# A change to a kernel

A Trainium2 kernel in raw Bass. Each change is traced through the code before it is run; then its result is given, and at the end why.

## The inputs

From the reference program:

~~~python
D_MODEL = 1024
BATCH = 1
SEQ = 512
DEPTH = 1
DEC_BATCH = 1
DEC_SEQ = 1024
PAST_LEN = 128
MIX_DIM = D_MODEL
POOL_WINDOWS = (2, 4, 8, 16)
N_POOL_GROUPS = len(POOL_WINDOWS)
POOL_DIM = MIX_DIM // 2
POOL_GROUP_DIM = POOL_DIM // N_POOL_GROUPS
N_HEADS = 8
QK_NOPE_DIM = 64
QK_ROPE_DIM = 32
V_HEAD_DIM = 64
ATTN_DIM = N_HEADS * V_HEAD_DIM
Q_LORA_RANK = 384
KV_LORA_RANK = 256
ROPE_THETA = 10000.0
Q_BLOCK = 128
IN_PROJ_DIM = POOL_DIM + Q_LORA_RANK + KV_LORA_RANK + QK_ROPE_DIM
N_EXPERTS = 16
CAPACITY_FACTOR = 2
FFN_HIDDEN = 512
LN_EPS = 1e-5
RMS_EPS = 1e-6
DEEPNORM_ALPHA = (2.0 * DEPTH) ** 0.25
DEEPNORM_BETA = (8.0 * DEPTH) ** -0.25
kernel_name = "hybrid_pool_mla_expert_choice_encoder"
_drawn_inputs = setup_inputs
def setup_inputs(seed: int = 0) -> dict:
    key = jax.random.key(seed)
    ks = jax.random.split(key, 24)
    f32 = jnp.float32
    L = DEPTH
    def nrm(k, shape, scale):
        return jax.random.normal(k, shape, f32) * scale
    return {
        "x_prompt": jax.random.normal(ks[0], (BATCH, SEQ, D_MODEL), f32),
        "x_sample": jax.random.normal(ks[1], (DEC_BATCH, DEC_SEQ, D_MODEL), f32),
        "ln_in_g": 1.0 + nrm(ks[2], (D_MODEL,), 0.02),
        "ln_in_b": nrm(ks[3], (D_MODEL,), 0.02),
        "w_in": nrm(ks[4], (L, D_MODEL, IN_PROJ_DIM), D_MODEL ** -0.5),
        "w_pool": nrm(ks[5], (L, N_POOL_GROUPS, POOL_GROUP_DIM, POOL_GROUP_DIM), POOL_GROUP_DIM ** -0.5),
        "pool_scale": 1.0 + nrm(ks[6], (L, POOL_DIM), 0.1),
        "q_norm_g": 1.0 + nrm(ks[7], (L, Q_LORA_RANK), 0.02),
        "w_uq": nrm(ks[8], (L, Q_LORA_RANK, N_HEADS * (QK_NOPE_DIM + QK_ROPE_DIM)), Q_LORA_RANK ** -0.5),
        "kv_norm_g": 1.0 + nrm(ks[9], (L, KV_LORA_RANK), 0.02),
        "w_ukv": nrm(ks[10], (L, KV_LORA_RANK, N_HEADS * (QK_NOPE_DIM + V_HEAD_DIM)), KV_LORA_RANK ** -0.5),
        "w_o": nrm(ks[11], (L, MIX_DIM, D_MODEL), MIX_DIM ** -0.5 * DEEPNORM_BETA),
        "ln1_g": 1.0 + nrm(ks[12], (L, D_MODEL), 0.02),
        "ln1_b": nrm(ks[13], (L, D_MODEL), 0.02),
        "w_router": nrm(ks[14], (L, D_MODEL, N_EXPERTS), D_MODEL ** -0.5),
        "w_gate": nrm(ks[15], (L, N_EXPERTS, D_MODEL, FFN_HIDDEN), D_MODEL ** -0.5),
        "w_up": nrm(ks[16], (L, N_EXPERTS, D_MODEL, FFN_HIDDEN), D_MODEL ** -0.5),
        "w_down": nrm(ks[17], (L, N_EXPERTS, FFN_HIDDEN, D_MODEL), FFN_HIDDEN ** -0.5 * DEEPNORM_BETA),
        "ln2_g": 1.0 + nrm(ks[18], (L, D_MODEL), 0.02),
        "ln2_b": nrm(ks[19], (L, D_MODEL), 0.02),
    }
def setup_inputs(seed=0):
    import zlib
    import numpy as np
    out = dict(_drawn_inputs(seed))
    spreads = {}
    factors = {'ln_in_b': 2.879,
     'q_norm_g': 8.0,
     'kv_norm_g': 8.0,
     'ln2_g': 24.351,
     'ln2_b': 23.88,
     'pool_scale': 4.472,
     'ln1_g': 2.677,
     'ln1_b': 3.73}
    for name, (base, spread) in spreads.items():
        noise = np.random.default_rng([zlib.crc32(name.encode()), seed]).standard_normal(out[name].shape)
        drawn = base * np.exp(spread * noise) if base else spread * noise
        out[name] = __import__('jax').numpy.asarray(drawn.astype(out[name].dtype))
    for name, factor in factors.items():
        out[name] = (out[name] * factor).astype(out[name].dtype)
    return out
~~~

## The kernel

This version passes the check below. Parts that the changes do not touch are left out, as marked.

~~~python
from contextlib import ExitStack
import concourse.bass as bass
from concourse import mybir
import numpy as np
F32, F32R, U32, I32 = mybir.dt.float32, mybir.dt.float32r, mybir.dt.uint32, mybir.dt.int32
ALU, ACT, AX = mybir.AluOpType, mybir.ActivationFunctionType, mybir.AxisListType
P = 128
D = 1024
S_SAMPLE, S_PROMPT = 1024, 512
T = S_SAMPLE + S_PROMPT
N_TILES = T // P
SAMPLE_TILES = S_SAMPLE // P
# ... lines 13 to 18 left out
N_EXPERTS, FFN = 16, 512
CAP_SAMPLE, CAP_PROMPT = 2 * S_SAMPLE // N_EXPERTS, 2 * S_PROMPT // N_EXPERTS
# ... lines 21 to 23 left out
KD = D // P
# ... lines 25 to 28 left out
    def sb(self, name, shape, dt=F32):
        return self.ctx.enter_context(self.nc.sbuf_tensor(name, shape, dt))
    def ps(self, name, shape=(P, 512)):
        return self.ctx.enter_context(self.nc.psum_tensor(name, list(shape), F32))
    def sem(self, name):
        self.sems.append(self.ctx.enter_context(self.nc.semaphore(name)))
        return self.sems[-1]
# ... lines 36 to 38 left out
    for n, after in zip(numbers, numbers[1:] + [None]):
# ... lines 40 to 48 left out
def f32(ap):
    return ap.bitcast(F32)
def phase_project(nc, ident, dram, late, handed):
    with ExitStack() as ctx:
# ... lines 53 to 103 left out
        filled = m.sem("a_filled")
# ... lines 105 to 184 left out
        def _(pool):
# ... lines 186 to 197 left out
            def latent_rms(j, s):
                pool.wait_ge(sq_done, 2 * (2 * j + s + 1))
                pool.tensor_tensor(rms[:, s, :], mean_sq[:, s, :], eps[:, 1:3], ALU.add).then_inc(rms_eps, 1)
                pool.wait_ge(rms_eps, 2 * j + s + 1)
                pool.tensor_tensor(rms[:, s, :], rms[:, s, :], half_neg[:, :], ALU.pow).then_inc(rms_done, 1)
            pool.wait_ge(filled, 4)
# ... lines 204 to 291 left out
        def _(dve):
# ... lines 293 to 302 left out
            def normalise(j, s):
# ... lines 304 to 307 left out
                nc.vector.tensor_scalar(x0[:, s, :], x_in[:, s, :], moments[:, s, 0:1], rstd[:, s:s + 1],
                                        ALU.subtract, ALU.mult).then_inc(x_centred, 1)
                dve.wait_ge(x_centred, 2 * j + s + 1)
                nc.vector.tensor_tensor(x0[:, s, :], x0[:, s, :], ln_g[:, :], ALU.mult).then_inc(x_scaled, 1)
            def rest_x0T(j, s, slot):
                for h in range(2):
                    dve.wait_ge(tr_hi_done, 2 * (2 * j + s) + h + 1)
                    hi = x0T_hi[slot][:, 4 * h:4 * h + 4, s * P:(s + 1) * P]
# ... lines 316 to 318 left out
            def scale_latents(j, s, position):
                dve.wait_ge(rms_done, 2 * j + s + 1)
                t = 2 * j + s
                nc.vector.tensor_scalar(lat[:, s, 0:Q_RANK], ps_lat[0][:, 0:Q_RANK], rms[:, s, 0:1], None,
                                        ALU.mult).then_inc(lat_scaled, 1)
                nc.vector.tensor_scalar(lat[:, s, Q_RANK:], ps_lat[1][:, 0:KV_RANK], rms[:, s, 1:2], None,
                                        ALU.mult).then_inc(lat_scaled, 1)
# ... lines 326 to 328 left out
                nc.vector.tensor_tensor(kr_cos[:, s, :], raw, cos, ALU.mult).then_inc(kr_products, 1)
                nc.vector.tensor_tensor(kr_sin[:, s, :], raw, sin, ALU.mult).then_inc(kr_products, 1)
# ... lines 331 to 333 left out
                for h in range(2):
                    a = kr_cos[:, s:s + 1, h * half:(h + 1) * half].to_broadcast([P, 2, half])
                    b = kr_sin[:, s:s + 1, (1 - h) * half:(2 - h) * half].to_broadcast([P, 2, half])
                    nc.vector.tensor_tensor(both[:, :, h * half:(h + 1) * half], a, b, ALU.add).then_inc(lat_scaled, 1)
            def scale_latT(j, s):
# ... lines 339 to 341 left out
                nc.vector.tensor_tensor(qT[:, :, s * P:(s + 1) * P], ps_qr[:, 0:Q_RANK].rearrange("p (k t) -> p k t", t=P),
                                        q_g[:, :].unsqueeze(2).to_broadcast([P, QT_, P]), ALU.mult).then_inc(latT_scaled, 1)
                nc.vector.tensor_tensor(kvT[:, :, s * P:(s + 1) * P], ps_kv[:, 0:KV_RANK].rearrange("p (k t) -> p k t", t=P),
                                        kv_g[:, :].unsqueeze(2).to_broadcast([P, KVT_, P]), ALU.mult).then_inc(latT_scaled, 1)
# ... lines 346 to 360 left out
            dve.wait_ge(filled, 4)
# ... lines 362 to 499 left out
def phase_attention(nc, ident, dram, late, handed):
    with ExitStack() as ctx:
# ... lines 502 to 579 left out
        def _(sp):
            v_rows = dram["v"].rearrange("(t p) c -> p t c", p=P)
            def load_v(column, head):
                sp.dma_start(f32(v_parts[:, :, head, :, :].rearrange("p t a v -> p t (a v)")),
                             v_rows[:, :, bass.ds(column, 2 * V_DIM)]).then_inc(v_loaded[head], 16)
# ... lines 585 to 628 left out
        def _(pool):
# ... lines 630 to 633 left out
            for start, n in ((0, S_SAMPLE), (S_SAMPLE, S_PROMPT)):
# ... lines 635 to 639 left out
                for g, window in enumerate(POOL_WINDOWS):
# ... lines 641 to 648 left out
                    src, dst, other = u_in, sum_a, sum_b
                    pool.tensor_tensor(dst[:, 1:width], u_in[:, 0:width - 1], u_in[:, 1:width], ALU.add).then_inc(window_step, 1)
                    steps += 1
                    reach, size = 1, 2
                    while size < window:
                        src, dst, other = dst, other, dst
                        half = size // 2
                        lo, hi = reach + half, width - (reach - 1) - half
                        pool.wait_ge(window_step, steps)
                        pool.tensor_tensor(dst[:, lo:hi], src[:, lo - half:hi - half], src[:, lo + half:hi + half], ALU.add).then_inc(window_step, 1)
# ... lines 659 to 662 left out
                    pool.tensor_tensor(dst[:, body], dst[:, body], inv_count[:, 0:n], ALU.mult).then_inc(window_step, 1)
# ... lines 664 to 749 left out
        def _(dve):
            def widen_weights(i):
# ... lines 752 to 754 left out
                for dst, src, size in ((0, NOPE, ROPE), (ROPE, NOPE + half, half), (ROPE + half, NOPE, half), (2 * ROPE, 0, NOPE)):
                    nc.vector.tensor_copy(wq_wide[:, :, :, dst:dst + size], wq_raw[:, :, :, src:src + size]).then_inc(wq_widened, 1)
# ... lines 757 to 769 left out
            def rotate(i, b):
# ... lines 771 to 774 left out
                nc.vector.tensor_tensor(q_work[:, :], ps_q[:, :], q_table[:, position:position + BLK], ALU.mult).then_inc(q_rotated, 1)
# ... lines 776 to 778 left out
            def maximum(i, n):
# ... lines 780 to 782 left out
                nc.vector.tensor_reduce(neg_max[:, n % 2, 0:count], ps_s[n % 2][:, :].rearrange("p (x c) -> p x c", x=count),
                                        op=ALU.max, axis=AX.X, negate=True).then_inc(max_done, 1)
# ... lines 785 to 795 left out
            def divide(i, unit):
# ... lines 797 to 802 left out
                nc.vector.tensor_tensor(o_out[:, b % 2, o_cols(unit)], ps_unit[unit][0:V_DIM, :], o_low[:, unit % 2, :], ALU.add).then_inc(o_added, 1)
# ... lines 804 to 852 left out
        def _(pe):
# ... lines 854 to 923 left out
            def step(i, last=False):
# ... lines 925 to 943 left out
                nc.tensor.transpose(ps_q[inv_as_rows], inv_sum[:, :, :].rearrange("p h t -> p (h t)"), ident[:, :]).then_inc(inv_turned, 1)
# ... lines 945 to 958 left out
class AttentionStart:
# ... lines 960 to 962 left out
    def load_weights(self, nc, sp, dram, q_column, head):
        w_q = dram["w_uq"].rearrange("(t p) (h c) -> p t (h c)", p=P, c=QK)
        w_k = dram["w_ukv"].rearrange("(t p) (h c) -> t p h c", p=P, c=NOPE + V_DIM)
        sp.dma_start(self.wq_raw[:, :, :, :].rearrange("p t h c -> p t (h c)"),
                     w_q[:, :, bass.ds(q_column, 2 * QK)]).then_inc(self.wq_loaded, 16)
        for k in range(KVT_):
            sp.dma_start(self.wk_raw[:, k, :, :], w_k[k][:, bass.ds(head, 2), 0:NOPE]).then_inc(self.wk_loaded, 16)
class ExpertWeights:
# ... lines 971 to 974 left out
        self.dram = dram
        self.raw = m.sb("w_raw", [P, self.N_CHUNKS, self.CHUNK])
        self.hi = [m.sb(f"w_hi{c}", [P, self.CHUNK], F32R) for c in range(self.EARLY)]
# ... lines 978 to 980 left out
    def load(self, sp, e, c):
        if c in self.DOWN:
            rows = slice((c - 4) * 2 * P, (c - 3) * 2 * P)
            src = self.dram["w_down"][bass.ds(e, 1), rows, :].rearrange("e (k p) d -> p (e k) d", p=P)
            dst = self.raw[:, c, :].rearrange("p (k d) -> p k d", d=D)
        else:
            w = self.dram["w_gate" if c in self.GATE else "w_up"]
            cols = slice(c // 2 * self.HALF, (c // 2 + 1) * self.HALF)
            src = w[bass.ds(e, 1), :, cols].rearrange("e (k p) f -> p (e k) f", p=P)
            dst = self.raw[:, c, :].rearrange("p (k f) -> p k f", f=self.HALF)
        sp.dma_start(dst, src).then_inc(self.loaded[c], 16)
def phase_mix(nc, ident, dram, route, experts, late, first_rows):
    with ExitStack() as ctx:
        m = Scope(nc, ctx)
        w_raw = experts.raw[:, :, :].rearrange("p c (h d) -> p (c h) d", d=D)
        w_hi = [experts.hi[k // 2][:, k % 2 * D:(k % 2 + 1) * D] for k in range(KD)]
        w_lo = [experts.lo[k // 2][:, k % 2 * D:(k % 2 + 1) * D] for k in range(KD)]
        w_pool, pool_scale = m.sb("w_pool", [P, 4, P]), m.sb("pool_scale_all", [P, 4, P])
        d = m.sb("d", [P, 2, 4, P])
        mix_raw, inv_rows = m.sb("mix_raw", [P, 2, 4, P]), m.sb("inv_rows", [P, 2, 4, P])
        mix_hi, mix_lo = m.sb("mix_hi", [P, 2, KD, P], F32R), m.sb("mix_lo", [P, 2, KD, P], F32R)
# ... lines 1002 to 1007 stand in the diff
        logitsT, neg_max, e_logits = m.sb("logitsT", [N_EXPERTS, P]), m.sb("router_neg_max", [P, 1]), m.sb("e_logits", [P, N_EXPERTS])
        e_sum, e_inv = m.sb("e_sum", [P, 1]), m.sb("e_inv", [P, 1])
        quarter = lambda x: slice(32 * x, 32 * x + N_EXPERTS)
        SAMPLE_LISTS, PROMPT_LISTS, ALL_LISTS = slice(0, 32 + N_EXPERTS), slice(64, 96 + N_EXPERTS), slice(0, 96 + N_EXPERTS)
# ... lines 1012 to 1015 left out
        value, index = m.sb("topk_value", [P, CAP_SAMPLE + CAP_PROMPT]), m.sb("topk_index", [P, CAP_SAMPLE + CAP_PROMPT], U32)
        lists = m.sb("topk_lists", [P, 2, P])
        turned_second = m.sb("topk_turned_second", [P, 2, 2, N_EXPERTS])
        first_wins, token_f = m.sb("topk_first_wins", [P, 2, N_EXPERTS]), m.sb("topk_token_f", [P, 2, N_EXPERTS])
        ps_mix = [m.ps(f"ps_mix{s}", (P, D)) for s in range(2)]
        ps_t = [m.ps(f"ps_x1T{s}") for s in range(2)]
        ps_r, ps_a = m.ps("ps_router"), m.ps("ps_affinity")
        consts_loaded, ln_loaded, filled = m.sem("c_consts_loaded"), m.sem("c_ln_loaded"), m.sem("c_filled")
# ... lines 1024 to 1035 left out
        acc_done = m.sem("c_acc_done")
        x1_stored, acc_stored = [m.sem(f"c_x1_stored{s}") for s in range(2)], [m.sem(f"c_acc_stored{s}") for s in range(2)]
        t_done, t_copied, logits_done, logits_copied, logits_turned = (m.sem("c_" + x) for x in ("t_done", "t_copied", "logits_done", "logits_copied", "logits_turned"))
# ... lines 1039 to 1045 stand in the diff
        JOIN = sum(a + b for a, b in EARLY_TOPK.values())
        PROMPT_FIRST = 8 * JOIN
        TOPK_STEPS = 3 * (JOIN + PROMPT_ROUNDS) - 1 + 8
# ... lines 1049 to 1064 left out
        def _(sp):
            def load_d(s, slot):
                sp.dma_start(d[:, slot, :, :], dram["dT"].rearrange("(k p) t -> p k t", p=P)[:, :, bass.ds(s * P, P)]).then_inc(d_loaded[slot], 16)
# ... lines 1068 to 1077 left out
            def load_x0(s, slot):
                sp.dma_start(x0[:, slot, :], dram["x0"][bass.ds(s * P, P), :]).then_inc(x0_loaded[slot], 16)
# ... lines 1080 to 1094 left out
            def step(s, slot=None):
# ... lines 1096 to 1112 left out
                if has(s, 1):
                    t = s - 1
                    sp.wait_ge(x1_done, s)
                    sp.dma_start(dram["x1"][bass.ds(t * P, P), :], x1[:, 1 - slot, :]).then_inc(x1_stored[1 - slot], 16)
                    sp.wait_ge(acc_done, s)
                    sp.dma_start(dram["acc"][bass.ds(t * P, P), :], acc[:, 1 - slot, :]).then_inc(acc_stored[1 - slot], 16)
            steps(sp, step)
            for s in range(2):
                sp.wait_ge(x1_stored[s], 16 * N_TILES // 2)
                sp.wait_ge(acc_stored[s], 16 * N_TILES // 2)
# ... lines 1123 to 1129 stand in the diff
            pool.memset(left[(JOIN - 1) % 2][:, :], -1.0).then_inc(filled, 1)
            pool.memset(affT[:, :], -1.0).then_inc(filled, 1)
            pool.memset(lists[:, :, :], 0.0).then_inc(filled, 1)
            pool.wait_ge(filled, 6)
            pool.wait_ge(ln_loaded, 48)
            def step(s, slot=None):
                slot = s % 2 if slot is None else slot
                if not has(s, 0):
                    return
                pool.wait_ge(stats_done, s + 1)
                pool.tensor_tensor(rstd[:, slot:slot + 1], moments[:, slot, 1:2], eps[:, :], ALU.add).then_inc(eps_added, 1)
# ... lines 1141 to 1145 left out
                pool.tensor_tensor(x1[:, slot, :], x1[:, slot, :], ln_b[:, :], ALU.add).then_inc(x1_done, 1)
            steps(pool, step)
            for c in range(experts.EARLY - 1):
                pool.wait_ge(experts.hi_done, c + 1)
# ... lines 1150 to 1159 stand in the diff
                act.wait_ge(mix_scaled, s + 1)
                if not isinstance(s, int) or s >= 2:
                    act.wait_ge(wo_done, s - 1)
# ... lines 1163 to 1167 left out
            for n, k in enumerate(K_ORDER):
# ... lines 1169 to 1172 left out
            def step(s, slot=None):
                slot = s % 2 if slot is None else slot
                if has(s, 2):
                    act.wait_ge(logits_done, s - 1)
                    act.activation(logitsT[:, :], ps_r[0:N_EXPERTS, 0:P], ACT.Copy).then_inc(logits_copied, 1)
# ... lines 1178 to 1180 left out
                if has(s, 1):
# ... lines 1182 to 1184 left out
                    act.activation(acc[:, 1 - slot, :], x1[:, 1 - slot, :], ACT.Copy, scale=ALPHA).then_inc(acc_done, 1)
# ... lines 1186 to 1198 left out
            for c in range(experts.EARLY):
                act.wait_ge(experts.loaded[c], 16)
                act.activation(experts.hi[c][:, :], experts.raw[:, c, :], ACT.Copy).then_inc(experts.hi_done, 1)
        @block.vector
        def _(dve):
            def scale_attention(s, slot):
                dve.wait_ge(mix_loaded[slot], 16 * ((s - slot) // 2 + 1) if isinstance(s, int) else 8 * (s - slot) + 16)
                dve.wait_ge(inv_loaded[slot], 32 * ((s - slot) // 2 + 1) if isinstance(s, int) else 16 * (s - slot) + 32)
                nc.vector.tensor_tensor(mix_raw[:, slot, :, :], mix_raw[:, slot, :, :], inv_rows[:, slot, :, :], ALU.mult).then_inc(mix_scaled, 1)
            def rest_attention(s, slot):
                dve.wait_ge(mix_hi_done, s + 1)
                nc.vector.tensor_tensor(mix_lo[:, slot, 4:8, :], mix_raw[:, slot, :, :], f32(mix_hi[:, slot, 4:8, :]),
                                        ALU.subtract).then_inc(mix_lo_done, 1)
            def rest_pool(s, slot):
# ... lines 1213 to 1218 stand in the diff
                dve.wait_ge(w_hi_done, n + 1)
                nc.vector.tensor_tensor(w_lo[k], w_raw[:, n, :], f32(w_hi[k]), ALU.subtract).then_inc(w_lo_done, 1)
                if n == 1:
                    dve.wait_ge(consts_loaded, 32)
                    nc.vector.tensor_tensor(w_pool[:, :, :], w_pool[:, :, :], pool_scale[:, :, :], ALU.mult).then_inc(wp_scaled, 1)
                elif n == 3:
                    rest_pool(0, 0)
            scale_attention(1, 1)
            dve.wait_ge(ln_loaded, 48)
            dve.wait_ge(filled, 6)
            now, buffer, n_steps = affT, 0, 0
            def topk_round(r, rows, size, first=False, replace=(None, None)):
                nonlocal now, buffer, n_steps
                if not first:
                    dve.wait_ge(topk_step, n_steps - 1)
# ... lines 1234 to 1253 left out
            def step(s, slot=None):
# ... lines 1255 to 1259 left out
                if has(s, 2):
                    dve.wait_ge(logits_turned, s - 1)
                    dve.wait_ge(r_exp_done, s - 2)
                    nc.vector.tensor_reduce(neg_max[:, :], ps_a[:, 0:N_EXPERTS], op=ALU.max, axis=AX.X, negate=True).then_inc(r_max_done, 1)
                if has(s, 2):
# ... lines 1265 to 1268 left out
                    nc.vector.tensor_scalar(affinity[:, rows_of(s - 2)], e_logits[:, :], e_inv[:, :], None, ALU.mult).then_inc(r_aff_done, 1)
                if has(s, 0):
# ... lines 1271 to 1276 left out
                    nc.vector.scalar_tensor_tensor(out=x1[:, slot, :], in0=x0[:, slot, :], scalar=ALPHA, in1=ps_mix[slot][:, :],
                                                   op0=ALU.mult, op1=ALU.add).then_inc(summed, 1)
                    dve.wait_ge(summed, s + 1)
                    for h in range(2):
                        nc.vector.bn_stats(stats[:, slot, h, :], x1[:, slot, h * 512:(h + 1) * 512]).then_inc(stats_part, 1)
# ... lines 1282 to 1288 left out
                    nc.vector.tensor_scalar(x1[:, slot, :], x1[:, slot, :], moments[:, slot, 0:1], rstd[:, slot:slot + 1],
                                            ALU.subtract, ALU.mult).then_inc(centred, 1)
                    dve.wait_ge(centred, s + 1)
                    nc.vector.tensor_tensor(x1[:, slot, :], x1[:, slot, :], ln_g[:, :], ALU.mult).then_inc(scaled, 1)
                    if isinstance(s, int) and s == N_TILES - 1:
                        dve.wait_ge(x1_done, s)
                        dve.wait_ge(scaled, s + 1)
                        nc.vector.tensor_tensor(x1[:, slot, :], x1[:, slot, :], ln_b[:, :], ALU.add).then_inc(x1_done, 1)
# ... lines 1297 to 1323 left out
            for x, source in enumerate((index, value)):
                for part in range(4):
# ... lines 1326 to 1336 left out
                    else:
                        nc.vector.tensor_scalar(to, got, float(start), None, ALU.add).then_inc(topk_step, 1)
# ... lines 1339 to 1341 left out
            first, second = (lambda x: by_list(x)[:, :, 0:N_EXPERTS]), (lambda x: by_list(x)[:, :, 32:32 + N_EXPERTS])
            nc.vector.tensor_copy(turned_second[:, :, :, :], ps_r[:, 0:2 * P].rearrange("p (x q c) -> p x q c", x=2, q=2)[:, :, :, 32:32 + N_EXPERTS]).then_inc(merge_step, 1)
            dve.wait_ge(merge_step, 1)
            nc.vector.tensor_tensor(first_wins[:, :, :], first(1), turned_second[:, 1, :, :], ALU.is_ge).then_inc(merge_step, 1)
            nc.vector.tensor_tensor(route["gates"][:, :, :], first(1), turned_second[:, 1, :, :], ALU.max).then_inc(lists_copied, 1)
            nc.vector.tensor_tensor(token_f[:, :, :], first(0), turned_second[:, 0, :, :], ALU.subtract).then_inc(merge_step, 1)
            dve.wait_ge(merge_step, 3)
            nc.vector.tensor_tensor(token_f[:, :, :], token_f[:, :, :], first_wins[:, :, :], ALU.mult).then_inc(merge_step, 1)
            dve.wait_ge(merge_step, 4)
# ... lines 1351 to 1356 stand in the diff
                pe.wait_ge(d_loaded[slot], 16 * ((s - slot) // 2 + 1) if isinstance(s, int) else 8 * (s - slot) + 16)
                for g in range(4):
                    last = nc.tensor.matmul(ps_t[0][:, g * P:(g + 1) * P], w_pool[:, g, :], d[:, slot, g, :], start=True, stop=True)
                last.then_inc(pool_done, 1)
            def output_slices(s, slot, order):
                for n in order:
# ... lines 1363 to 1365 left out
                    for h in range(2):
                        cols = slice(h * 512, (h + 1) * 512)
# ... lines 1368 to 1370 left out
            def step(s, slot=None):
# ... lines 1372 to 1396 left out
                if has(s, 2):
                    nc.tensor.transpose(ps_a[:, 0:N_EXPERTS], logitsT[:, :], ident[0:N_EXPERTS, 0:N_EXPERTS]).then_inc(logits_turned, 1)
# ... lines 1399 to 1402 left out
                if has(s, 1):
                    pe.wait_ge(x1_done, s)
                    for h in range(2):
# ... lines 1406 to 1409 left out
                        for k in range(4):
                            last = nc.tensor.transpose(ps_t[h][:, k * P:(k + 1) * P],
                                                       x1[:, 1 - slot, (4 * h + k) * P:(4 * h + k + 1) * P], ident[:, :])
                        last.then_inc(t_done, 1)
                if has(s, 2):
                    pe.wait_ge(r_aff_done, s - 1)
                    rows = slice(0, rows_of(s - 2).stop)
                    nc.tensor.transpose(ps_a[rows, P:2 * P], affinity[:, rows], ident[:, :]).then_inc(aff_turned, 1)
            steps(pe, step)
            pe.wait_ge(topk_step, TOPK_STEPS)
            for x in range(2):
                last = nc.tensor.transpose(ps_r[:, x * P:(x + 1) * P], lists[:, x, :], ident[:, :])
# ... lines 1422 to 1431 stand in the diff
    def __init__(self, nc, m, dram, experts, g_wide, b_wide, unused):
        self.nc, self.dram = nc, dram
        rows = experts.raw[:, :, :].rearrange("p c (h d) -> p (c h) d", d=D)
        self.rows = [rows[:, t, :] for t in range(N_TILES)]
        self.ln_g, self.ln_b = m.sb("ln2_g_all", [P, D]), m.sb("ln2_b_all", [P, D])
# ... lines 1437 to 1442 left out
        self.loaded_by_experts = [16 * N_EXPERTS if t < again else 0 for t in range(N_TILES)]
        self.stored = m.sem("e_stored")
        (self.consts_loaded, self.filled, self.widened, self.stats_part, self.stats_by_vector, self.stats_by_scalar, self.eps_added,
         self.rstd_done, self.z_done, self.scaled, self.y_by_pool, self.y_by_vector) = (m.sem("e_" + x) for x in (
             "consts_loaded", "filled", "widened", "stats_part", "stats_by_vector", "stats_by_scalar", "eps_added",
# ... lines 1448 to 1468 left out
    def fill(self, pool):
        pool.memset(self.half_neg[:, :], -0.5).then_inc(self.filled, 1)
        pool.memset(self.eps[:, :], LN_EPS).then_inc(self.filled, 1)
    def deviations_and_sum(self, pool):
        def reciprocal_std(pair):
# ... lines 1474 to 1476 left out
            pool.tensor_tensor(self.rstd[:, at], self.moments[:, at, 1], self.eps[:, :], ALU.add).then_inc(self.eps_added, 1)
            pool.wait_ge(self.eps_added, pair + 1)
            pool.tensor_tensor(self.rstd[:, at], self.rstd[:, at], self.half_neg[:, :], ALU.pow).then_inc(self.rstd_done, 1)
        def add_bias(t):
# ... lines 1481 to 1484 left out
            pool.tensor_tensor(y, y, self.ln_b[:, :], ALU.add).then_inc(self.y_by_pool, 1)
        pool.wait_ge(self.filled, 2)
# ... lines 1487 to 1489 left out
        for pair in range(pairs):
# ... lines 1491 to 1494 left out
    def widen(self, act, to, source):
        act.wait_ge(self.consts_loaded, 32)
        act.activation(to[:, :], source[:, :], ACT.Copy).then_inc(self.widened, 1)
    def sums(self, act, t):
# ... lines 1499 to 1501 left out
        act.activation(self.unused[:, :], a, ACT.Copy, scale=1.0 / D, accum_out=self.moments[:, t, 0:1]).then_inc(self.stats_by_scalar, 1)
        act.wait_ge(self.stats_by_scalar, done + 1)
        act.activation(self.minus_mean[:, t:t + 1], self.moments[:, t, 0:1], ACT.Copy, scale=-(D ** -0.5)).then_inc(self.stats_by_scalar, 1)
# ... lines 1505 to 1517 left out
    def statistics_and_product(self, dve):
# ... lines 1519 to 1532 left out
        def product(t):
            self.wait_stats(dve, t)
            nc.vector.scalar_tensor_tensor(out=self.rows[t], in0=self.rows[t], scalar=self.moments[:, t, 0:1],
                                           in1=self.g_wide[:, :], op0=ALU.subtract, op1=ALU.mult).then_inc(self.z_done, 1)
        def finish(t):
# ... lines 1538 to 1542 left out
            nc.vector.scalar_tensor_tensor(out=y, in0=y, scalar=self.rstd[:, t:t + 1], in1=self.b_wide[:, :],
                                           op0=ALU.mult, op1=ALU.add).then_inc(self.y_by_vector, 1)
# ... lines 1545 to 1555 left out
def phase_experts(nc, ident, dram, route, experts, first_rows):
    with ExitStack() as ctx:
        m = Scope(nc, ctx)
        CS, CP = CAP_SAMPLE, CAP_PROMPT
        N = CS + CP
# ... lines 1561 to 1566 left out
        x_rows, x_rows_p = first_rows.sample, first_rows.prompt
        xT = m.sb("xT_hi_lo", [P, KD, 2 * N], F32R)
# ... lines 1569 to 1572 left out
        gather_at = [m.sb(f"gather_at{q}", [P, 1], U32) for q in range(2)]
# ... lines 1574 to 1580 left out
        ps_turn = [ps_x[pair % 2].rearrange("p (k t) -> p k t", t=2 * P) for pair in range(4)]
        hi_done, lo_done = experts.hi_done, experts.lo_done
        first_down_used = m.sem("d_first_down_used")
        gathered = first_rows.gathered
        scattered = [m.sem(f"d_scattered{q}") for q in range(2)]
        index_copied, lists_copied, zeroed, carried = m.sem("d_index_copied"), m.sem("d_lists_copied"), m.sem("d_zeroed"), m.sem("d_carried")
        x_turned, x_hi_done, x_lo_done = m.sem("d_x_turned"), m.sem("d_x_hi_done"), m.sem("d_x_lo_done")
# ... lines 1588 to 1595 left out
        def _(sp):
            for q in range(2):
                sp.wait_ge(gathered[q], 16)
# ... lines 1599 to 1603 left out
            sp.wait_ge(lo_done, N_CHUNKS * N_EXPERTS)
            sp.wait_ge(scattered[0], 16 * N_EXPERTS)
            for t in range(N_TILES):
                if t == SAMPLE_TILES:
                    sp.wait_ge(scattered[1], 16 * N_EXPERTS)
# ... lines 1609 to 1612 left out
        @block.gpsimd
        def _(pool):
            def pool_carrier():
# ... lines 1616 to 1626 stand in the diff
                                        rows[:, :], None, compute_op=ALU.add).then_inc(scattered[q], 16)
            pool.memset(zero[:, :], 0.0).then_inc(zeroed, 1)
            norm.fill(pool)
            pool.wait_ge(zeroed, 1)
            def gather_rows(e, carriers):
                pool.wait_ge(carried, carriers)
                for q in range(2):
                    pool.wait_ge(gathered[q], 16 * e)
                pool_carrier()
                copy_index(e)
                pool.wait_ge(carried, carriers + 1)
# ... lines 1638 to 1645 stand in the diff
                pool.wait_ge(yp_scaled, e)
                for q in range(2):
                    pool.wait_ge(scattered[q], 16 * e)
                pool_carrier()
                for q in range(2):
                    pool.tensor_copy(scatter_at[q][:, :], route["token"][q][:, bass.ds(e, 1)]).then_inc(lists_copied, 1)
                    pool.tensor_copy(gate_now[q][:, :], route["gate"][q][:, bass.ds(e, 1)]).then_inc(lists_copied, 1)
            def scatter_rows(e, carriers):
                pool.wait_ge(carried, carriers)
                pool.wait_ge(lists_copied, 4 * e + 4)
# ... lines 1656 to 1676 left out
        def _(act):
            def split(e, c, reuse=True):
# ... lines 1679 to 1683 left out
                        act.wait_ge(u_done, 4 * (e - 1) + c + 1)
                    else:
                        act.wait_ge(first_down_used if c == DOWN[0] else yp_done, e)
# ... lines 1687 to 1693 stand in the diff
                act.activation(hT[:, f, 0:N], h[:, f % 2, :], ACT.Copy).then_inc(h_hi_done, 1)
            for pair in range(4):
                round_x(0, pair)
            def step(e, first=False, last=False):
                for f in range(FT):
                    act.wait_ge(g_done, 4 * e + f + 1)
                    act.activation(g2[:, f % 2, :], ps_g[:, N:2 * N], ACT.Copy).then_inc(g2_copied, 1)
# ... lines 1701 to 1705 left out
                    act.activation(u2[:, f % 2, :], ps_u[:, N:2 * N], ACT.Copy).then_inc(u2_copied, 1)
                    if last and f == 1:
                        act.wait_ge(x_lo_done, 4 * N_EXPERTS)
# ... lines 1709 to 1714 left out
                if last:
                    act.wait_ge(u_added, 4 * N_EXPERTS)
# ... lines 1717 to 1724 left out
                act.wait_ge(lists_copied, 4 * e + 4)
# ... lines 1726 to 1729 left out
                act.activation(y_p_rest[:, :], ps_yp[CP:2 * CP, :], ACT.Copy, scale=gate_now[1][CP:2 * CP, :]).then_inc(yp_rest_scaled, 1)
            step(0, first=True)
            with act.Fori(1, N_EXPERTS - 1) as e:
                step(e)
            step(N_EXPERTS - 1, last=True)
            act.wait_ge(ys_scaled, N_EXPERTS)
            norm.sums_and_scale(act)
        @block.vector
        def _(dve):
            def split(e, c):
                dve.wait_ge(hi_done, N_CHUNKS * e + c + 1)
# ... lines 1741 to 1748 stand in the diff
                dve.wait_ge(h_hi_done, 4 * e + f + 1)
                for cols, at in ((slice(0, CS), N + CP), (slice(CS, N), N)):
# ... lines 1751 to 1753 left out
            for pair in range(4):
                rest_x(0, pair)
            def step(e, first=False, last=False):
                for f in range(FT):
                    dve.wait_ge(g2_copied, 4 * e + f + 1)
                    nc.vector.tensor_tensor(g[:, f % 2, :], ps_g[:, 0:N], g2[:, f % 2, :], ALU.add).then_inc(g_added, 1)
# ... lines 1760 to 1768 left out
                    nc.vector.tensor_tensor(u[:, f % 2, :], ps_u[:, 0:N], u2[:, f % 2, :], ALU.add).then_inc(u_added, 1)
                    dve.wait_ge(silu_done, 4 * e + f + 1)
                    dve.wait_ge(u_added, 4 * e + f + 1)
                    nc.vector.tensor_tensor(h[:, f % 2, :], sg[:, f % 2, :], u[:, f % 2, :], ALU.mult).then_inc(h_done, 1)
# ... lines 1773 to 1782 left out
                nc.vector.scalar_tensor_tensor(out=y_p[:, :], in0=ps_yp[0:CP, :], scalar=gate_now[1][0:CP, :], in1=y_p_rest[:, :],
                                               op0=ALU.mult, op1=ALU.add).then_inc(yp_scaled, 1)
            step(0, first=True)
            with dve.Fori(1, N_EXPERTS - 1) as e:
                step(e)
            step(N_EXPERTS - 1, last=True)
            norm.statistics_and_product(dve)
        @block.tensor
        def _(pe):
            def turn_pair(e, pair):
# ... lines 1793 to 1807 stand in the diff
                    if k == KD - 1:
                        nc.tensor.matmul(ps[:, 0:N], w_lo[chunk][:, at], xT[:, k, 0:N], start=False, stop=False)
                        last = nc.tensor.matmul(ps[:, 0:2 * N], w_hi[chunk][:, at], xT[:, k, :], start=False, stop=True)
                    else:
                        nc.tensor.matmul(ps[:, 0:2 * N], w_hi[chunk][:, at], xT[:, k, :], start=k == 0, stop=False)
                        nc.tensor.matmul(ps[:, 0:N], w_lo[chunk][:, at], xT[:, k, 0:N], start=False, stop=False)
# ... lines 1814 to 1823 left out
            def down(e, last_expert=False):
                pe.wait_ge(ys_scaled, e)
                hi = slice(0, CS)
# ... lines 1827 to 1889 left out
def build(nc, phases="ABCD"):
    dram = {}
    for name, shape in INPUTS.items():
        dram[name] = nc.dram_tensor("in_" + name, shape, F32, kind="ExternalInput").ap()
    for name, a in constants().items():
        dram[name] = nc.dram_tensor("in_" + name, a.shape, F32, kind="ExternalInput").ap()
    for name, shape in SCRATCH.items():
        dram[name] = nc.dram_tensor("scratch_" + name, shape, F32).ap()
    dram["y_prompt"] = nc.dram_tensor("y_prompt", (S_PROMPT, D), F32, kind="ExternalOutput").ap()
    dram["y_sample"] = nc.dram_tensor("y_sample", (S_SAMPLE, D), F32, kind="ExternalOutput").ap()
    with ExitStack() as ctx:
        m = Scope(nc, ctx)
        ident = m.sb("ident", [P, P])
        ident_zero = m.sem("ident_zero")
        with nc.Block() as block:
            @block.gpsimd
            def _(pool):
                pool.memset(ident[:, :], 0.0).then_inc(ident_zero, 1)
                pool.wait_ge(ident_zero, 1)
                pool.affine_select(out=ident[:, :], in_=ident[:, :], compare_op=ALU.not_equal, fill=1.0, base=0,
                                   pattern=[[-1, P]], channel_multiplier=1).then_inc(ident_zero, 1)
        late = Kept(m)
        with ExitStack() as both:
            handed = AttentionStart(Scope(nc, both))
            if "A" in phases:
                phase_project(nc, ident, dram, late, handed)
# ... lines 1916 to 1922 stand in the diff
            phase_mix(nc, ident, dram, route, experts, late, first_rows)
        if "D" in phases:
            phase_experts(nc, ident, dram, route, experts, first_rows)
def kernel(**inputs):
# ... lines 1927 to 1930 left out
    arrays = {"in_" + name: np.ascontiguousarray(inputs[name]).reshape(shape) for name, shape in INPUTS.items()}
# ... lines 1932 to 1934 left out
    return out["y_prompt"].reshape(1, S_PROMPT, D), out["y_sample"].reshape(1, S_SAMPLE, D)
~~~

## The check

Each version is built for the chip and then run in the instruction-level simulator with its race detector on. The run must end, and the outputs must be finite and agree with the reference within bounds. A version can fail by a data race, a semaphore race, a deadlock, NaN or inf, wrong values, a read of memory that it has not written, or a refusal by the build. The simulator fills memory that was never written with NaN and refuses most reads of bytes that still belong to an earlier tile.

## Change 1, to the kernel above

~~~diff
--- before.py
+++ after.py
@@ -1002,6 +1002,7 @@
         x0, x1, acc = m.sb("x0_again", [P, 2, D]), m.sb("x1", [P, 2, D]), m.sb("acc_out", [P, 2, D])
         ln_g, ln_b = m.sb("ln1_g_all", [P, D]), m.sb("ln1_b_all", [P, D])
         stats, moments, rstd = m.sb("ln1_stats", [P, 2, 2, 6]), m.sb("ln1_moments", [P, 2, 2]), m.sb("ln1_rstd", [P, 2])
+        second_half = m.sb("c_second_half", [P, 1])
         half_neg, eps, carrier = m.sb("c_minus_half", [P, 1]), m.sb("c_eps", [P, 1]), m.sb("c_wait_carrier", [P, 1])
         x1T = m.sb("x1T", [P, KD, P])
         w_router = m.sb("w_router", [P, KD, N_EXPERTS])
@@ -1039,7 +1040,7 @@
         r_max_done, r_exp_done, r_inv_done, r_aff_done, aff_turned, aff_copied = (
             m.sem("c_" + x) for x in ("r_max_done", "r_exp_done", "r_inv_done", "r_aff_done", "aff_turned", "aff_copied"))
         topk_step, lists_turned, lists_copied = m.sem("c_topk_step"), m.sem("c_lists_turned"), m.sem("c_lists_copied")
-        merge_step = m.sem("c_merge_step")
+        merge_step, half_known = m.sem("c_merge_step"), m.sem("c_half_known")
         K_ORDER = (4, 5, 6, 7, 0, 1, 2, 3)
         ROUNDS, PROMPT_ROUNDS = CAP_SAMPLE // 8, CAP_PROMPT // 8
         EARLY_TOPK = {N_TILES - 3: (0, 2), N_TILES - 2: (1, 2), N_TILES - 1: (1, 1), N_TILES: (0, 3), N_TILES + 1: (0, 0)}
@@ -1123,7 +1124,6 @@
         @block.gpsimd
         def _(pool):
             clear_numbers(pool, late.done_with)
-            pool.memset(first_rows.prompt[:, :], 0.0).then_inc(first_rows.zeroed, 1)
             pool.memset(half_neg[:, :], -0.5).then_inc(filled, 1)
             pool.memset(eps[:, :], LN_EPS).then_inc(filled, 1)
             pool.memset(affinity[:, :], 0.0).then_inc(filled, 1)
@@ -1150,10 +1150,10 @@
                 pool.tensor_tensor(experts.lo[c][:, :], experts.raw[:, c, :], f32(experts.hi[c][:, :]), ALU.subtract).then_inc(experts.lo_done, 1)
             for s in range(2):
                 pool.wait_ge(x1_stored[s], 16 * N_TILES // 2)
-            pool.wait_ge(lists_copied, 2)
-            for q, rows in enumerate(first_rows.into):
-                pool.indirect_dma_start(rows, None, dram["x1"],
-                                        bass.IndirectOffsetOnAxis(ap=route["token"][q][0:rows.shape[0], 0:1], axis=0)).then_inc(first_rows.gathered[q], 16)
+            for q, (rows, source) in enumerate(zip(first_rows.into, first_rows.sources(dram))):
+                pool.wait_ge(lists_copied, q + 2)
+                pool.indirect_dma_start(rows, None, source,
+                                        bass.IndirectOffsetOnAxis(ap=route["rows"][q][:, 0:1], axis=0)).then_inc(first_rows.gathered[q], 16)
         @block.scalar
         def _(act):
             def round_attention(s, slot):
@@ -1213,6 +1213,7 @@
                 dve.wait_ge(pool_hi_done, s + 1)
                 nc.vector.tensor_tensor(mix_lo[:, slot, 0:4, :], ps_t[0][:, :].rearrange("p (k t) -> p k t", t=P),
                                         f32(mix_hi[:, slot, 0:4, :]), ALU.subtract).then_inc(pool_lo_done, 1)
+            nc.vector.tensor_reduce(second_half[:, :], ident[:, CAP_PROMPT:2 * CAP_PROMPT], op=ALU.add, axis=AX.X).then_inc(half_known, 1)
             scale_attention(0, 0)
             rest_attention(0, 0)
             for n, k in enumerate(K_ORDER):
@@ -1351,6 +1352,8 @@
             nc.vector.tensor_tensor(token_f[:, :, :], token_f[:, :, :], turned_second[:, 0, :, :], ALU.add).then_inc(merge_step, 1)
             dve.wait_ge(merge_step, 5)
             nc.vector.tensor_copy(route["tokens"][:, :, :], token_f[:, :, :]).then_inc(lists_copied, 1)
+            dve.wait_ge(half_known, 1)
+            nc.vector.tensor_scalar(route["rows"][1], token_f[:, 1, :], 2.0, second_half[:, 0:1], ALU.mult, ALU.add).then_inc(lists_copied, 1)
         @block.tensor
         def _(pe):
             def pool_product(s, slot):
@@ -1422,10 +1425,11 @@
             last.then_inc(lists_turned, 1)
 class ExpertRows:
     def __init__(self, m):
-        self.sample, self.prompt = m.sb("x_rows_sample", [CAP_SAMPLE, D]), m.sb("x_rows_prompt", [P, D])
-        self.into = (self.sample[:, :], self.prompt[0:CAP_PROMPT, :])
+        self.sample, self.prompt = m.sb("x_rows_sample", [CAP_SAMPLE, D]), m.sb("x_rows_prompt_halves", [P, D // 2])
+        self.into = (self.sample[:, :], self.prompt[:, :])
         self.gathered = [m.sem(f"rows_gathered{q}") for q in range(2)]
-        self.zeroed = m.sem("rows_zeroed")
+    def sources(self, dram):
+        return dram["x1"], dram["x1"].rearrange("t (h c) -> (t h) c", h=2)
 class OutputNorm:
     SUMS_ON_SCALAR = (2, 4, 6, 8, 10)
     ENDS_ON_VECTOR = (3, 6, 9, 11)
@@ -1616,11 +1620,10 @@
                 pool.tensor_tensor(carrier[:, :], zero[:, :], zero[:, :], ALU.add).then_inc(carried, 1)
             def copy_index(e):
                 for q in range(2):
-                    pool.tensor_copy(gather_at[q][:, :], route["token"][q][:, bass.ds(e, 1)]).then_inc(index_copied, 1)
-            def gather(q, rows):
-                n = rows.shape[0]
-                pool.indirect_dma_start(rows[:, :], None, dram["x1"],
-                                        bass.IndirectOffsetOnAxis(ap=gather_at[q][0:n, 0:1], axis=0)).then_inc(gathered[q], 16)
+                    pool.tensor_copy(gather_at[q][:, :], route["rows"][q][:, bass.ds(e, 1)]).then_inc(index_copied, 1)
+            def gather(q):
+                pool.indirect_dma_start(first_rows.into[q], None, first_rows.sources(dram)[q],
+                                        bass.IndirectOffsetOnAxis(ap=gather_at[q][:, 0:1], axis=0)).then_inc(gathered[q], 16)
             def scatter_add(q, rows):
                 n = rows.shape[0]
                 pool.indirect_dma_start(dram["acc"], bass.IndirectOffsetOnAxis(ap=scatter_at[q][0:n, 0:1], axis=0),
@@ -1638,8 +1641,8 @@
                 pool.wait_ge(index_copied, 2 * e)
                 pool.wait_ge(x_turned, 4 * e)
                 pool_carrier()
-                gather(0, x_rows)
-                gather(1, x_rows_p[0:CP, :])
+                gather(0)
+                gather(1)
             def copy_lists(e, carriers):
                 pool.wait_ge(carried, carriers)
                 pool.wait_ge(ys_scaled, e)
@@ -1687,7 +1690,7 @@
                 act.activation(w_hi[c][:, :], raw[:, c, :], ACT.Copy).then_inc(hi_done, 1)
             def round_x(e, pair):
                 act.wait_ge(x_turned, 4 * e + pair + 1)
-                act.activation(xT[:, 2 * pair:2 * pair + 2, 0:N],
+                act.activation(xT[:, pair:pair + 5:4, 0:N],
                                ps_turn[pair][:, :, 0:N], ACT.Copy).then_inc(x_hi_done, 1)
             def round_h(e, f):
                 act.wait_ge(h_done, 4 * e + f + 1)
@@ -1741,8 +1744,8 @@
                 nc.vector.tensor_tensor(w_lo[c][:, :], raw[:, c, :], f32(w_hi[c][:, :]), ALU.subtract).then_inc(lo_done, 1)
             def rest_x(e, pair):
                 dve.wait_ge(x_hi_done, 4 * e + pair + 1)
-                hi = f32(xT[:, 2 * pair:2 * pair + 2, 0:N])
-                nc.vector.tensor_tensor(xT[:, 2 * pair:2 * pair + 2, N:2 * N],
+                hi = f32(xT[:, pair:pair + 5:4, 0:N])
+                nc.vector.tensor_tensor(xT[:, pair:pair + 5:4, N:2 * N],
                                         ps_turn[pair][:, :, 0:N], hi,
                                         ALU.subtract).then_inc(x_lo_done, 1)
             def rest_h(e, f):
@@ -1793,15 +1796,11 @@
                 if pair == 0:
                     for q in range(2):
                         pe.wait_ge(gathered[q], 16 * e + 16)
-                    if isinstance(e, int) and e == 0:
-                        pe.wait_ge(first_rows.zeroed, 1)
                 elif pair > 1:
                     pe.wait_ge(x_lo_done, 4 * e + pair - 1)
-                for k in range(2):
-                    src = slice((2 * pair + k) * P, (2 * pair + k + 1) * P)
-                    nc.tensor.transpose(ps_turn[pair][:, k, 0:P], x_rows[:, src], ident[:, :])
-                    last = nc.tensor.transpose(ps_turn[pair][:, k, P:2 * P], x_rows_p[:, src], ident[:, :])
-                last.then_inc(x_turned, 1)
+                for x, k in enumerate((pair, pair + 4)):
+                    nc.tensor.transpose(ps_turn[pair][:, x, 0:P], x_rows[:, k * P:(k + 1) * P], ident[:, :])
+                nc.tensor.transpose(ps_turn[pair][:, :, P:P + CP], x_rows_p[:, pair * P:(pair + 1) * P], ident[:, :]).then_inc(x_turned, 1)
             def gate_or_up(ps, chunk, f, done):
                 for k in range(KD):
                     at = slice(k * HALF + f % 2 * P, k * HALF + (f % 2 + 1) * P)
@@ -1916,7 +1915,8 @@
             if "B" in phases:
                 phase_attention(nc, ident, dram, late, handed)
         tokens, gates = m.sb("route_token", [P, 2, N_EXPERTS], U32), m.sb("route_gate", [P, 2, N_EXPERTS])
-        route = {"tokens": tokens, "gates": gates,
+        halves = m.sb("route_prompt_halves", [P, N_EXPERTS], U32)
+        route = {"tokens": tokens, "gates": gates, "rows": [tokens[:, 0, :], halves[:, :]],
                  "token": [tokens[:, q, :] for q in range(2)], "gate": [gates[:, q, :] for q in range(2)]}
         experts, first_rows = ExpertWeights(m, dram), ExpertRows(m)
         if "C" in phases:
~~~

### Trace

1. The hunks, in order:
   - `second_half` [P,1] is new in the mix phase.
   - Semaphore `half_known` is new.
   - The Pool memset of `first_rows.prompt` goes.
   - The first gather takes `route["rows"]` and `sources`, with waits of `q + 2`.
   - DVE gains a reduce of `ident` into `second_half`.
   - DVE gains a `tensor_scalar` into `route["rows"][1]`, a third `lists_copied`.
   - `ExpertRows.prompt` becomes [128,512] and `zeroed` goes.
   - `copy_index` and `gather` use the half-row indices.
   - `round_x` and `rest_x` use chunks `pair:pair + 5:4`.
   - `turn_pair` issues three transposes per pair where it issued four, and loses the `zeroed` wait.
   - `halves` [P,16] U32 is new in the outer scope.

2. `second_half`: the reduce reads `ident[:, 64:128]` and writes [P,1]. Row p of the identity has its one at column p, so the sum is 0 for p = 0..63 and 1 for p = 64..127. `ident` is written in an earlier `nc.Block`, and DVE only reads it. The consumer is preceded by `dve.wait_ge(half_known, 1)`, which meets the Trainium skill's warning (VectorE) that a [P,1] statistic used as the next scalar operand is stale without a semaphore. Nothing else in the printed lines writes `second_half`. Closed.

3. The index: `token_f[:, 1, :] * 2 + second_half`. The last write of `token_f` is the add that makes `merge_step` 5, and `dve.wait_ge(merge_step, 5)` stands before both readers. The largest token is 1535, so the largest index is 3071, exact in fp32. The output is U32, as for the `tensor_copy` into `tokens`. The operands are an immediate and an fp32 [P,1] pointer; the skill's scalar section allows an fp32 immediate beside another scalar.

4. Does `token_f[:, 1, :]` hold the prompt token on partitions 64..127? The prompt lists have only 64 places, and `lists` starts at 0.0. If places 64..127 stayed 0, those rows would fetch half row 1, which belongs to sample token 0, and the values would be wrong. The copy loop body is partly left out.
   Evidence comes from the gates. `act.activation(y_p_rest[:, :], ps_yp[CP:2 * CP, :], ACT.Copy, scale=gate_now[1][CP:2 * CP, :])` uses the prompt gate on partitions 64..127. In `rest_h`, prompt hi sits at hT columns 128:192 and prompt lo at N = 192, so ps_yp rows 64..127 are the lo parts of the same 64 tokens. Their gates must therefore already be copies of places 0..63, or the passing version would lose the correction.

5. Are the tokens copied the same way? `for x, source in enumerate((index, value))` runs the same `for part in range(4)` for both, and the `+ 8` in `TOPK_STEPS` is 2 × 4 increments. So four parts exist for the index as well as for the value. The index branch adds `float(start)`, which gives global tokens, as the old gather into `dram["x1"]` required. The merge runs over all partitions: `first_wins` compares duplicated values and selects duplicated tokens. The suspicion closes on the printed gate use and loop header, with the part table itself unseen.

6. `lists_copied`: the gates maximum gives 1, the tokens copy 2, the rows scalar 3, all on DVE in queue order, and the skill calls that queue strict FIFO. For q = 0 Pool waits for 2, and `rows[0]` is `tokens[:, 0, :]`, written by the second increment. For q = 1 it waits for 3, and `halves` is written by the third. No other engine increments this semaphore in the printed lines.

7. The sources: `x1` is (1536,1024), and `"t (h c) -> (t h) c"` gives (3072,512), contiguous. Row 2t is columns 0..511 of token t, row 2t+1 columns 512..1023. The destination [128,512] agrees with 128 indices. Index partition 5 with token 1100 gives 2200; partition 69 gives 2201. Both `x1_stored` waits stand before the gathers, so all x1 rows have landed.

8. Removed zeroing: previously partitions 64..127 of the prompt buffer were read by a transpose without being gathered. Now the DMA writes all 128 partitions × 512 columns. For e = 0, `pe.wait_ge(gathered[q], 16)` covers both buffers, so the lost `zeroed` wait guards nothing still present. For e = 1..15 the waits are 16e + 16, i.e. 32, ..., 256.

9. Rewriting the gather buffers: `gather_rows(e)` waits for `gathered` 16e before `gather_at` is rewritten, `index_copied` 2e and `x_turned` 4e before the DMAs. `x_turned` still rises once per pair, now on the last of three transposes, and the skill's tensor page states that matmuls complete in program order. So 4e implies every transpose of the previous expert has read its rows.

10. `turn_pair` by hand: `ps_turn[pair]` is [128,2,256] in one 2 KiB bank. Pair 0 puts sample chunks 0 and 4 at x = 0, 1, columns 0:128. The prompt transpose takes x_rows_p columns 0:128, and its output column j is partition j. Columns 0..63 land at x = 0, 128:192 (half 0, chunk 0); 64..127 land at x = 1, 128:192 (half 1, chunk 4). Pair 3: source columns 384:512 are chunk 3 for half 0 and 896:1024, chunk 7, for half 1. Readers take `[:, :, 0:192]`, all written.

11. The output [128,2,64] has 128 elements against a 128-column input, unit inner step, fp32. The partitions come from dim 0. The skill does not say that a builder demands a two-dimensional transpose output; the hardware pattern is legal. Start bits are no danger, since none of these transposes accumulates and clearing leaves data.

12. `xT[:, pair:pair + 5:4]`: pair 0 gives 0,4; pair 1 gives 1,5; pair 3 is 3:8:4, giving 3,7. `round_x` and `rest_x` agree, and all eight chunks are covered once. Would a matmul use chunk 1 before pair 1 under an old per-pair wait? `gate_or_up` loops k = 0..7 with no wait within the printed loop, so it cannot stage chunks by pair. The caller's waits are left out, but pairs 0..3 must all be complete even for its old k = 7.

13. Space: prompt rows shrink by 2048 bytes, additions are 64 bytes and one tiny tile. One semaphore is added in the mix phase and one leaves the outer scope. `x_rows_p` might be passed to `OutputNorm` as a [P,D] scratch; the constructor call is left out, so nothing printed shows such a mismatch.

14. Weighing: the riskiest new access is the half-row gather on partitions 64..127. It is closed by the gate use on `CP:2 * CP` with the shared copy loop. Remaining doubt rests on the three-dimensional transpose output and unseen uses of the narrower buffer. The forecast is a pass.

Verdict before the run: it passes the check (chance of passing: 82 in 100).

### Result

The version passed the check.

## Why change 1 passed

A near version failed with a data race:

~~~text
RaceCondition: Serialization hazard (Pool instruction with Q7 core 4 writing SBUF partitions 64-79 then Pool instruction with Q7 core 0 writing SBUF partitions 64-79): the earlier instruction is Pool instruction #140 and engine Pool is only synchronized with Pool instructions through #134 when the current instruction issues; two Q7 cores both reading, or both writing, the same 16 SBUF partitions at the same time can corrupt data and hang the Pool engine (seen on trn2 hardware). Make the Pool engine wait for the earlier instruction's completion before it issues the current one.
Earlier instruction:
[cut]
~~~

From that version to this one:

~~~diff
--- before.py
+++ after.py
@@ -1041,5 +1041,5 @@
             m.sem("c_" + x) for x in ("r_max_done", "r_exp_done", "r_inv_done", "r_aff_done", "aff_turned", "aff_copied"))
         topk_step, lists_turned, lists_copied = m.sem("c_topk_step"), m.sem("c_lists_turned"), m.sem("c_lists_copied")
-        merge_step = m.sem("c_merge_step")
+        merge_step, half_known = m.sem("c_merge_step"), m.sem("c_half_known")
         K_ORDER = (4, 5, 6, 7, 0, 1, 2, 3)
         ROUNDS, PROMPT_ROUNDS = CAP_SAMPLE // 8, CAP_PROMPT // 8
@@ -1131,7 +1131,5 @@
             pool.memset(affT[:, :], -1.0).then_inc(filled, 1)
             pool.memset(lists[:, :, :], 0.0).then_inc(filled, 1)
-            pool.memset(second_half[0:CAP_PROMPT, :], 0.0).then_inc(filled, 1)
-            pool.memset(second_half[CAP_PROMPT:2 * CAP_PROMPT, :], 1.0).then_inc(filled, 1)
-            pool.wait_ge(filled, 8)
+            pool.wait_ge(filled, 6)
             pool.wait_ge(ln_loaded, 48)
             def step(s, slot=None):
@@ -1216,4 +1214,5 @@
                 nc.vector.tensor_tensor(mix_lo[:, slot, 0:4, :], ps_t[0][:, :].rearrange("p (k t) -> p k t", t=P),
                                         f32(mix_hi[:, slot, 0:4, :]), ALU.subtract).then_inc(pool_lo_done, 1)
+            nc.vector.tensor_reduce(second_half[:, :], ident[:, CAP_PROMPT:2 * CAP_PROMPT], op=ALU.add, axis=AX.X).then_inc(half_known, 1)
             scale_attention(0, 0)
             rest_attention(0, 0)
@@ -1228,5 +1227,5 @@
             scale_attention(1, 1)
             dve.wait_ge(ln_loaded, 48)
-            dve.wait_ge(filled, 8)
+            dve.wait_ge(filled, 6)
             now, buffer, n_steps = affT, 0, 0
             def topk_round(r, rows, size, first=False, replace=(None, None)):
@@ -1354,4 +1353,5 @@
             dve.wait_ge(merge_step, 5)
             nc.vector.tensor_copy(route["tokens"][:, :, :], token_f[:, :, :]).then_inc(lists_copied, 1)
+            dve.wait_ge(half_known, 1)
             nc.vector.tensor_scalar(route["rows"][1], token_f[:, 1, :], 2.0, second_half[:, 0:1], ALU.mult, ALU.add).then_inc(lists_copied, 1)
         @block.tensor
~~~

The place that could break most easily is the flag that turns a token into a half-row index. It must be 0 on partitions 0..63 and 1 on 64..127. This version computes it on the Vector engine over all partitions from `ident[:, CAP_PROMPT:2 * CAP_PROMPT]`: row p holds a one in those columns only for p of 64 or more. `dve.wait_ge(half_known, 1)` orders it before its use as a scalar.

The near version wrote the flag with two Pool memsets. The one on `second_half[CAP_PROMPT:2 * CAP_PROMPT, :]` starts at partition 64, so core 0 writes partitions 64-79. The message has an earlier Pool instruction, #140, with core 4 writing those partitions. The lower-half memset covers only 64 partitions, hence cores 0 to 3, so #140 is likely the `lists` memset or another full-height one just before. `pool.wait_ge(filled, 8)` stood only after both new memsets, which was too late.

The deciding rule comes from the message: two Q7 cores must not both write the same 16 partitions at once, even in different tensors. The Trainium skill's GPSIMD page adds that consecutive Pool instructions are no barrier between cores. The remaining printed memsets cover tiles from start 0 where their shapes are printed, and the new reduce uses no Q7 core.

Half indices and strided chunks agree: pair 3 fills chunks 3 and 7.

On a chip. No chip run of this version is shown, and a pass in the simulator leaves that open.

The trace in hindsight. The forecast was right. Steps 2, 7, 10 and 12 carry it: flag, index 2t or 2t+1, and chunks `pair` and `pair + 4`. The trace never reached the hazard the near version shows, a Pool instruction starting at partition 64; step 2 checked only the value of the flag and its semaphore. Steps 4 and 5 inferred duplicated prompt tokens from gate use and a loop header, with the part table left out; the pass supports that inference. Steps 12 and 13 also leaned on left-out callers. The pass settles that the builder accepts the three-dimensional transpose output of step 11 and that no unseen use of the narrower buffer fails the check.

To carry over. When a per-partition constant is built by Pool writes to partition slices, count the Q7 cores from each slice's start and look for a completion wait after earlier Pool instructions on the same partitions, even when the tensors differ.
